# A change to a kernel

A Trainium2 kernel in raw Bass. Each change is traced through the code before it is run; then its result is given, and at the end why.

## The inputs

From the reference program:

~~~python
D_MODEL = 2048
BATCH = 1
SEQ = 256
DEPTH = 1
BRANCH_W = D_MODEL // 2
N_BRANCH = 3
RW_HEAD = 64
RW_HEADS = BRANCH_W // RW_HEAD
RW_DECAY_RANK = 64
RW_AAA_RANK = 64
RW_LN_EPS = 64e-5
RW_COLS = 4 * BRANCH_W + RW_DECAY_RANK + RW_AAA_RANK
SSD_HEAD = 64
SSD_HEADS = BRANCH_W // SSD_HEAD
SSD_GROUPS = 4
SSD_STATE = 128
SSD_CONV = 4
SSD_CHUNK = 128
SSD_XBC = BRANCH_W + 2 * SSD_GROUPS * SSD_STATE
SSD_COLS = BRANCH_W + SSD_XBC + SSD_HEADS
SSD_NORM_EPS = 1e-5
SC_CONV = 3
SC_COLS = 4 * BRANCH_W
GATE_COLS = N_BRANCH * D_MODEL
IN_COLS = RW_COLS + SSD_COLS + SC_COLS + GATE_COLS
NORM_EPS = 1e-6
kernel_name = "hybrid_rwkv7_mamba2_shortconv_gated_merge"
_drawn_inputs = setup_inputs
def setup_inputs(seed: int = 0) -> dict:
    key = jax.random.key(seed)
    ks = jax.random.split(key, 24)
    f32 = jnp.float32
    nrm = lambda k, shape, s: jax.random.normal(k, shape, f32) * s
    dt0 = jnp.exp(jax.random.uniform(ks[14], (DEPTH, SSD_HEADS), f32) * (np.log(0.1) - np.log(0.001)) + np.log(0.001))
    return {
        'x': nrm(ks[0], (BATCH, SEQ, D_MODEL), 1.0),
        'norm_w': 1.0 + nrm(ks[1], (DEPTH, D_MODEL), 0.05),
        'w_in': nrm(ks[2], (DEPTH, D_MODEL, IN_COLS), D_MODEL ** -0.5),
        'rw_mu': jax.random.uniform(ks[3], (DEPTH, RW_COLS), f32),
        'rw_w0': jax.random.uniform(ks[4], (DEPTH, BRANCH_W), f32, -6.0, 1.0),
        'rw_w2': nrm(ks[5], (DEPTH, RW_DECAY_RANK, BRANCH_W), 0.5 * RW_DECAY_RANK ** -0.5),
        'rw_a0': nrm(ks[6], (DEPTH, BRANCH_W), 0.5),
        'rw_a2': nrm(ks[7], (DEPTH, RW_AAA_RANK, BRANCH_W), 0.5 * RW_AAA_RANK ** -0.5),
        'rw_kk': 0.85 + nrm(ks[8], (DEPTH, BRANCH_W), 0.05),
        'rw_ka': 1.0 + nrm(ks[9], (DEPTH, BRANCH_W), 0.05),
        'rw_rk': nrm(ks[10], (DEPTH, RW_HEADS, RW_HEAD), 0.1),
        'rw_ln_w': 1.0 + nrm(ks[11], (DEPTH, BRANCH_W), 0.05),
        'rw_ln_b': nrm(ks[12], (DEPTH, BRANCH_W), 0.01),
        'ssd_conv_w': nrm(ks[13], (DEPTH, SSD_CONV, SSD_XBC), SSD_CONV ** -0.5),
        'ssd_conv_b': nrm(ks[15], (DEPTH, SSD_XBC), 0.01),
        'ssd_dt_bias': dt0 + jnp.log(-jnp.expm1(-dt0)),
        'ssd_a_log': jnp.log(jax.random.uniform(ks[16], (DEPTH, SSD_HEADS), f32, 1.0, 16.0)),
        'ssd_d': 1.0 + nrm(ks[17], (DEPTH, SSD_HEADS), 0.1),
        'ssd_norm_w': 1.0 + nrm(ks[18], (DEPTH, BRANCH_W), 0.05),
        'sc_conv_w': nrm(ks[19], (DEPTH, SC_CONV, BRANCH_W), SC_CONV ** -0.5),
        'w_branch': nrm(ks[20], (DEPTH, N_BRANCH, BRANCH_W, D_MODEL), BRANCH_W ** -0.5),
        'w_out': nrm(ks[21], (DEPTH, D_MODEL, D_MODEL), D_MODEL ** -0.5),
        'final_norm_w': 1.0 + nrm(ks[22], (D_MODEL,), 0.05),
    }
def setup_inputs(seed=0):
    import zlib
    import numpy as np
    out = dict(_drawn_inputs(seed))
    spreads = {}
    factors = {'rw_w2': 8.0,
     'rw_kk': 28.144,
     'rw_ka': 4.437,
     'rw_ln_w': 5.436,
     'rw_ln_b': 41.175,
     'ssd_conv_b': 8.0,
     'ssd_d': 2.846,
     'ssd_norm_w': 3.939}
    for name, (base, spread) in spreads.items():
        noise = np.random.default_rng([zlib.crc32(name.encode()), seed]).standard_normal(out[name].shape)
        drawn = base * np.exp(spread * noise) if base else spread * noise
        out[name] = __import__('jax').numpy.asarray(drawn.astype(out[name].dtype))
    for name, factor in factors.items():
        out[name] = (out[name] * factor).astype(out[name].dtype)
    return out
~~~

## The kernel

This version passes the check below. Parts that the changes do not touch are left out, as marked.

~~~python
from contextlib import ExitStack
import numpy as np
import concourse.bass as bass
from concourse import mybir
F32 = mybir.dt.float32
F32R = mybir.dt.float32r
ALU = mybir.AluOpType
ACT = mybir.ActivationFunctionType
AX = mybir.AxisListType
P = 128
D = 2048
T = 256
W = 1024
KT = D // P
CT = W // P
NG, NS = 4, 128
RW0 = 0
RANKS = 4 * W
SSD0 = RANKS + 128
DT0 = SSD0 + 2 * W + 2 * NG * NS
# ... lines 21 to 24 left out
KC = 4
CW = 256
OW = 512
OUT_BANK = (2, 0, 2, 0)
X_BANK = (4, 5, 6, 7, 0, 1)
BLK = 16
CL = 64
NC = T // CL
CPB = P // CL
MU, W0, A0, KK, KA, RK, LNW, LNB, NW, SNW = 0, 33, 41, 49, 57, 65, 73, 81, 89, 105
ROWS0 = 113
CVW, CVB, SCW = 128, 192, 208
DTH, DTL, DTE = P + 16, P + 32, P + 48
ROWS1 = 104
# ... lines 39 to 44 left out
GATE_Q = 8
# ... lines 46 to 58 left out
def build_program(nc, x, norm_w, w_in, rw_mu, rw_w0, rw_w2, rw_a0, rw_a2, rw_kk, rw_ka, rw_rk, rw_ln_w, rw_ln_b,
# ... lines 60 to 62 left out
    with ctx:
# ... lines 64 to 77 left out
        xtok = o[:, :, :, :].rearrange("p b j t -> p b (j t)")
# ... lines 79 to 84 left out
        lots = sb("lots", [P, 44, T])
        def lot(a, n=1):
            return lots[:, a, :] if n == 1 else lots[:, a:a + n, :]
        def flat(a, n):
            return lots[:, a:a + n, :].rearrange("p a t -> p (a t)")
        sh = lot(0, 4)
        gg = lot(5)
        kd = lot(14)
        qq = lot(4, 4)
        bd = lot(8)
        kk, k2, kh, bv = (lot(n) for n in range(9, 13))
        nm = flat(9, 2).rearrange("p (b c e n) -> p b c e n", b=2, e=2, c=CPB)
# ... lines 97 to 102 stand in the diff
        xs2, xst = lot(19), lot(20).rearrange("p (b n) -> p b n", b=2)
        sga, ls = lot(21, 2), lot(23)
        seg = flat(21, 3).rearrange("p (e n) -> p e n", e=2)
        vt = lot(25).rearrange("p (b e n) -> p b e n", b=2, e=2)
        xx = flat(26, 2)
# ... lines 108 to 118 left out
        sol_n = lots[0:32, 32, :].rearrange("p (s t) -> p s t", s=BLK)
# ... lines 120 to 131 left out
        prm = sb("prm", [P, 256])
# ... lines 133 to 136 left out
        ident = sb("ident", [P, P])
        mask4 = flat(0, 2).rearrange("p (a t) -> p a t", a=4)
        m16s = lot(2)[:, 0:P]
        mask64 = sb("mask64", [P, 4, CL])
        m16c = sb("m16c", [P, CL])
        m16b = lot(13)[:, 0:P]
        par = sb("par", [P, 2, BLK])
        id32 = sb("id32", [P, 32])
        head1 = sb("head1", [P, P])
        ones = sb("ones", [P, P])
        centre = sb("centre", [P, P])
# ... lines 148 to 152 left out
        rowst = sb("rowst", [P, 24])
# ... lines 154 to 157 left out
        zeros = sb("zeros", [P, 256 + NC * (CL + 1)])
        t1, g1 = (zeros[:, n * P:(n + 1) * P].rearrange("p (q n) -> p q n", q=4) for n in range(2))
        steps = zeros[:, 256:].rearrange("p (c t) -> p c t", c=NC)
# ... lines 161 to 166 left out
        dtc = sb("dtc", [16, 4])
# ... lines 168 to 171 left out
        ps = ctx.enter_context(nc.psum_tensor("ps", [P, 8, 512], F32))
# ... lines 173 to 181 left out
        by_tile = "a (r c) -> (a r) c"
        rows = [(MU, rw_mu.rearrange(by_tile, c=P)), (W0, rw_w0.rearrange(by_tile, c=P)),
                (A0, rw_a0.rearrange(by_tile, c=P)), (KK, rw_kk.rearrange(by_tile, c=P)),
                (KA, rw_ka.rearrange(by_tile, c=P)), (RK, rw_rk.rearrange("a (r e) c -> (a r) (e c)", e=2)),
                (LNW, rw_ln_w.rearrange(by_tile, c=P)), (LNB, rw_ln_b.rearrange(by_tile, c=P)),
                (NW, norm_w.rearrange(by_tile, c=P)), (SNW, ssd_norm_w.rearrange(by_tile, c=P)),
                (CVW, ssd_conv_w.rearrange("a k (r c) -> (a k r) c", c=P)),
                (CVB, ssd_conv_b.rearrange(by_tile, c=P)),
                (SCW, sc_conv_w.rearrange("a k (r c) -> (a k r) c", c=P))]
        x_in, prm_in, lora_in, dtp_in, dsk_in = (sem(n) for n in ("x_in", "prm_in", "lora_in", "dtp_in", "dsk_in"))
        first_x_in = [sem(f"first_x_in{b}") for b in range(4)]
        raw_in = [sem(f"raw_in{n}") for n in range(RING)]
# ... lines 194 to 208 stand in the diff
        def _(sp):
            for b in range(2):
                for h in range(2):
                    half = slice(h * 1024, h * 1024 + 1024)
                    sp.dma_start(xtok[:, b, half], x[0, b * P:(b + 1) * P, half]).then_inc(first_x_in[2 * b + h], 16)
            def slot_free(c):
                sp.wait_ge(lo_done, c - (RING - 1))
            def strip(c, cols, widths=(P, P), first=False, quarters=range(4)):
                for q in quarters:
                    if not first:
                        slot_free(c + q)
                    for at, c0, w in ((0, cols[0], widths[0]), (P, cols[1], widths[1])):
                        src = w_in[0, q * KC * P:(q + 1) * KC * P, bass.ds(c0, w)].rearrange("(k p) c -> p k c", p=P)
                        sp.dma_start(raw[:, q, :, at:at + w], src).then_inc(raw_in[q], 16)
            def block_chunk(c, slot, src):
                slot_free(c)
                for k in (1, 0):
                    sp.dma_start(raw_o[:, slot, k, :], src(k)).then_inc(raw_in[slot], 16)
# ... lines 227 to 236 stand in the diff
            load_lora(0)
            for n in range(4):
                c0 = SSD0 + 2 * W + n * 256
                strip(4 + 4 * n, (c0, c0 + P))
            strip(20, (W, 0))
            strip(24, (2 * W, 3 * W))
# ... lines 243 to 245 left out
            def main(j, last):
                c = PRE + j * ITER
                strip(c, (SSD0 + W + j * P, SSD0 + j * P))
                strip(c + 4, (SC0 + j * P, SC0 + W + j * P))
                cols = (SC0 + 2 * W + j * P, SC0 + 3 * W + j * P)
                strip(c + 8, cols, quarters=range(0, 1))
# ... lines 252 to 271 left out
            for n in range(3):
                br = 2 - n
                base = MAIN_END + n * 4 * GATES
                with sp.Fori(0, 4) as i:
                    for y in range(GATES):
                        def src(k):
                            if y < GATE_Q:
                                return w_in[0, (2 * y + k) * P:(2 * y + k + 1) * P, bass.ds(i * OW + (GATE0 + br * D), OW)]
                            kt = 2 * (y - GATE_Q) + k
# ... lines 281 to 283 left out
            for b in range(2):
                sp.dma_start(xtok[:, b, :], x[0, b * P:(b + 1) * P, :]).then_inc(x_in, 16)
            sp.dma_start(fnw, final_norm_w.rearrange("(a n) -> a n", a=1).broadcast_to([P, D])).then_inc(x_in, 16)
# ... lines 287 to 290 left out
            def store(b, lo, hi):
                sp.dma_start(out[0, b * P:(b + 1) * P, lo:hi], z[:, b, lo:hi]).then_inc(s["stored"], 16)
            sp.wait_ge(s["f_ok"], 1)
            store(0, 0, 512)
            sp.wait_ge(s["f_hi"], 1)
            store(0, 1024, D)
            sp.wait_ge(s["f_ok"], 2)
            store(0, 512, 1024)
            sp.wait_ge(s["f_ok"], 3)
            store(1, 0, 512)
            sp.wait_ge(s["f_hi"], 2)
            store(1, 1024, 1536)
            sp.wait_ge(s["f_ok"], 4)
            store(1, 512, 1024)
            sp.wait_ge(s["stored"], 7 * 16)
        @block.gpsimd
        def _(pool):
            gp = nc.gpsimd
# ... lines 309 to 313 left out
            gp.memset(eps3[:, 2:3], 1e-5).then_inc(s["const_z"], 1)
            pool.wait_ge(s["const_z"], 1)
# ... lines 316 to 319 left out
            for m, base in ((mask4[:, 0, :], -1), (mask4[:, 1, :], 0), (m16s, -1),
                            (causal[:, 0:P], 0), (causal[:, 256:384], 0)):
                gp.affine_select(out=m, in_=m, compare_op=ALU.is_ge, fill=0.0, base=base,
                                 pattern=[[1, P]], channel_multiplier=-1)
            h1 = head1[:].rearrange("p (e u) -> p e u", e=2)
            gp.affine_select(out=h1, in_=h1, compare_op=ALU.is_ge, fill=0.0, base=0,
                             pattern=[[-64, 2], [0, 64]], channel_multiplier=1).then_inc(s["const_z"], 1)
            pool.wait_ge(s["const_z"], 2)
            for m, n in ((mask4[:, 0, :], CPB), (mask4[:, 1, :], CPB), (m16s, 8), (m16b, 8)):
                v = m.rearrange("p (b u) -> p b u", b=n)
                gp.affine_select(out=v, in_=v, compare_op=ALU.is_ge, fill=0.0, base=0,
                                 pattern=[[-(P // n), n], [0, P // n]], channel_multiplier=1).then_inc(s["const_b"], 1)
            pool.wait_ge(s["const_b"], 4)
            v16 = m16b.rearrange("p (b u) -> p b u", b=8)
            gp.affine_select(out=v16, in_=v16, compare_op=ALU.is_ge, fill=0.0, base=BLK - 1,
                             pattern=[[BLK, 8], [0, BLK]], channel_multiplier=-1)
# ... lines 336 to 341 stand in the diff
                gp.tensor_tensor(kh, kk, krin, ALU.mult).then_inc(s["kh_ok"], 1)
            def main(j, last):
                pool.wait_ge(s["kh_ok"], j + 1)
                pool.wait_ge(s["sig_wa"], j + 1)
                gp.tensor_tensor(bv, kh, sga[:, 1, :], ALU.mult).then_inc(s["bv_ok"], 1)
                pool.wait_ge(tile_out, j * ITER_TILES + PRE_TILES + 6)
                gp.tensor_tensor(scx[:, 2:2 + T], scb[:, 1, :], scb[:, 2, :], ALU.mult).then_inc(s["sc_cx"], 1)
                if not last:
                    kk_unit(j + 1)
            pool.wait_ge(s["sc_mm"], NG)
            gp.memset(t64[:], 0.0).then_inc(s["pad_z"], 1)
            kk_unit(0)
            with gp.Fori(0, CT - 1) as j:
# ... lines 355 to 358 left out
            for j in range(CT):
                last = gp.tensor_tensor(sqs[:, j, :], o[:, 1, j, :], o[:, 1, j, :], ALU.mult)
            last.then_inc(s["sq_ok"], 1)
            pool.wait_ge(s["sq_ok"], 1)
            gp.tensor_tensor(sqs[:, 0:8:2, :], sqs[:, 0:8:2, :], sqs[:, 1:8:2, :], ALU.add).then_inc(s["sq_ok"], 1)
# ... lines 364 to 369 stand in the diff
            sc.activation(rowst[:, 6:7], zeros[:, 0:1], ACT.Sqrt)
            for b in range(2):
                for h in range(2):
                    act.wait_ge(first_x_in[2 * b + h], 16)
                    at = b * D + h * 1024
                    sc.activation(work[:, at:at + 1024], xtok[:, b, h * 1024:h * 1024 + 1024], ACT.Square,
                                  accum_out=rowst[:, 8 + 2 * b + h:9 + 2 * b + h]).then_inc(s["x_sq"], 1)
                    if h == 0:
                        if b == 0:
                            act.wait_ge(s["const_z"], 1)
                        act.wait_ge(s["x_sq"], 3 * b + 1)
                        sc.activation(rowst[:, b:b + 1], rowst[:, 8 + 2 * b:9 + 2 * b], ACT.Identity, scale=1.0 / D,
# ... lines 382 to 388 stand in the diff
                    act.wait_ge(chunk_used, c - (RING - 1))
# ... lines 390 to 397 stand in the diff
                    act.wait_ge(tile_done, strip + 1)
                else:
                    act.wait_ge(chunk_used, strip * 4 + 4)
                sc.activation(dst, ps[:, bank + t, T:2 * T], ACT.Copy).then_inc(low_out, 1)
            def first_tap(ch, src, dst):
                sc.activation(dst, src[:, 0:T], ACT.Identity, scale=prm[:, bass.ds(ch + CVW, 1)],
                              bias=prm[:, bass.ds(ch + CVB, 1)]).then_inc(s["tap_ok"], 1)
            def low_shift(a, t, bank, strip):
                low(strip, t, bank, pq[:, ORDER[2 * a + t], 1:1 + T])
            def kept(j, w):
                act.wait_ge(tile_out, PRE_TILES + j * ITER_TILES - 3 + ORDER[w])
                sc.activation(qq[:, w, :], pq[:, w, 1:1 + T], ACT.Copy, scale=omm[:, bass.ds(j + w * CT, 1)]
                              ).then_inc(s["qq_ok"], 1)
            for k in range(KT):
                act.wait_ge(s["x_tr"], k + 1)
                sc.activation(hhi[:, k, :], ps[:, X_BANK[k % 6], 0:T], ACT.Copy,
# ... lines 414 to 419 stand in the diff
                sc.activation(ksq, sh[:, 1, :], ACT.Square, scale=prm[:, bass.ds(j + KK, 1)]).then_inc(s["kk_sq"], 1)
                sc.activation(kk, sh[:, 1, :], ACT.Copy, scale=prm[:, bass.ds(j + KK, 1)]).then_inc(s["kk_ok"], 1)
            def kk_root(j):
                act.wait_ge(s["kk_max"], j + 1)
                sc.activation(knrm, ksq, ACT.Sqrt).then_inc(s["kk_rt"], 1)
            def half_logits(j):
                act.wait_ge(s["lora_mm"], j + 1)
                sc.activation(tanhs[:, 0, :], A[:, 0:T], ACT.Tanh, scale=0.5, bias=halfb[:, bass.ds(j, 1)])
                sc.activation(tanhs[:, 1, :], C[:, 0:T], ACT.Tanh, scale=0.5,
                              bias=halfb[:, bass.ds(j + CT, 1)]).then_inc(s["tanh_wa"], 1)
                act.wait_ge(s["tanh_wa"], j + 1)
                sc.activation(sga, tanhs, ACT.Identity, scale=0.5, bias=eps3[:, 3:4]).then_inc(s["sig_wa"], 1)
            for c in range(PRE):
# ... lines 433 to 445 left out
                if c == 26:
                    act.wait_ge(s["dt_tr"], 1)
                    sc.activation(dat[:].rearrange("p w b h -> p (w b h)"), E[:, 0:64], ACT.Copy).then_inc(s["dat_ok"], 1)
                if c == 4:
                    act.wait_ge(s["const_m"], 1)
# ... lines 451 to 453 left out
                    sc.activation(dts[:, 0, :], ps[0:16, 3, T:2 * T], ACT.Identity, bias=dtc[:, 0:1]).then_inc(low_out, 1)
                    act.wait_ge(tile_out, 1)
                    sc.activation(qq[:, 0, :], pq[:, 0, 1:1 + T], ACT.Copy, scale=omm[:, 32:33]).then_inc(s["qq_ok"], 1)
                if c % 4 == 0 and 8 <= c <= 20:
# ... lines 458 to 462 left out
                    for t in range(2):
                        m = 2 * (c // 4 - 2) + t
                        act.wait_ge(tile_out, m + 3)
                        if m >= 2:
                            act.wait_ge(s["bc_ok"], m - 1)
                        first_tap(8 + m, (xp, xp2)[t], (cv, cv2)[t])
                    for t in range(2):
                        m = 2 * (c // 4 - 2) + t
                        act.wait_ge(s["bc_s"], 3 * m + 3)
                        sc.activation((cvt, cvt2)[t], (cv, cv2)[t], ACT.Tanh, scale=0.5).then_inc(s["bc_th"], 1)
# ... lines 473 to 475 left out
                    kept(0, 1)
                    kept(0, 0)
                if c == 23:
                    act.wait_ge(s["ranks_sh"], 1)
                    sc.activation(lr[0:64, :], lshift[0:64, :], ACT.Tanh)
# ... lines 481 to 487 stand in the diff
                    act.wait_ge(s["acs_ok"], 1)
                    act.dma_start(acs_d.rearrange("j (e t) -> (j e) t", e=2), acs[:]).then_inc(s["acs_st"], 16)
            def gate_split(n, i, y):
                base = MAIN_END + n * 4 * GATES
                split_hi(base + i * GATES + y, (base + y) % RING, (base + y) // RING + 1 + i * (GATES // RING))
            def sigmoids(n, i, first=False):
                if first:
                    act.wait_ge(tile_out, MAIN_TILES)
                for b in range(2):
# ... lines 497 to 501 left out
                    if not first:
                        act.wait_ge(s["gy_ok"], g - 1)
                    sc.activation(sgt[:, b, :], ps[:, 2 + b, :], ACT.Sigmoid).then_inc(tile_out, 1)
            def main(j, last):
# ... lines 506 to 511 left out
                for t in range(2 * (LAST + GATES) if last else SLOTS):
# ... lines 513 to 524 left out
                    if t == 0:
                        act.wait_ge(s["cum"], j + 1)
                        sc.activation(steps[:, :, 1:], ls.rearrange("p (c t) -> p c t", c=NC), ACT.Exp, scale=-EXP_M_HALF)
                        sc.activation(gg, ls, ACT.Exp, scale=EXP_M_HALF).then_inc(s["exps"], 1)
# ... lines 529 to 534 left out
                    if t == 26:
                        act.wait_ge(s["bon_ok"], j + 1)
                        sc.activation(bon, bon, ACT.Identity, bias=prm[:, bass.ds(j + LNB, 1)]).then_inc(s["bon_b"], 1)
# ... lines 538 to 543 left out
                    if t == 6:
# ... lines 545 to 547 left out
                        sc.activation(xx4[:, :, 0:4:3, :].rearrange("p b e n -> p e b n"), by_head(ps[:, 6:8, T + P:2 * T]),
                                      ACT.Copy).then_inc(s["vt_ok"], 1)
# ... lines 550 to 555 left out
                    if t == 10:
                        act.wait_ge(s["acb_in"], j * 16 + 16)
                        for e in range(2):
                            for b in range(2):
                                op = sc.activation(seg[:, e, b * T:(b * T + T) if b == 0 else 384],
                                                   acb[:, e, b * P:T], ACT.Relu, scale=-1.0,
                                                   bias=dat[:, 0, b, bass.ds(2 * j + e, 1)])
                        op.then_inc(s["seg_ok"], 1)
                        act.wait_ge(s["seg_ok"], j + 1)
                        sc.activation(seg, seg, ACT.Exp, scale=-1.0).then_inc(s["seg_e"], 1)
# ... lines 566 to 612 left out
                    if t == 28:
                        act.wait_ge(s["sc_f"], j + 1)
                        sc.activation(ohi[:, bass.ds(j, 1), :], scf.unsqueeze(1), ACT.Copy).then_inc(s["oc_hi"], 1)
# ... lines 616 to 624 left out
                    if t == V_VAR + 1:
                        act.wait_ge(s["var_mm"], j + 1)
                        sc.activation(nrm[:, 0:P], C[:, 0:P], ACT.Sqrt, scale=1.0 / 64, bias=eps3[:, 1:2])
                        for e in range(2):
                            op = sc.activation(nrm[side(e), P:T], B[side(1 - e), P:T], ACT.Sqrt, scale=1.0 / 64,
                                               bias=eps3[side(e), 1:2])
# ... lines 631 to 645 left out
            def split_merged(i):
                act.wait_ge(s["mt"], i + 1)
                src = ps[:, 4 + 2 * (i % 2):6 + 2 * (i % 2), :].rearrange("p a (k t) -> p (a k) t", k=2)
                sc.activation(hhi[:, 4 * i:4 * i + 4, :], src, ACT.Copy).then_inc(s["m_hi"], 1)
            for n in range(3):
                if n > 0:
# ... lines 652 to 654 left out
                    for half in range(2):
                        r = slice(4 * half, 4 * half + 4)
                        sc.activation(ohi[:, r, :], o[:, 2 - n, r, :], ACT.Copy).then_inc(s["osp_hi"], 1)
                def gates(i, tail=False, group_norm=False):
                    for y in range(GATES):
# ... lines 660 to 665 left out
                        if group_norm and y == 6:
                            for g in range(4):
                                act.wait_ge(s["gn_mm"], g + 1)
                                sc.activation(sqs[:, g, :], ps[:, 4 + g, 0:T], ACT.Sqrt, scale=1.0 / 256,
                                              bias=eps3[:, 2:3]).then_inc(s["gn_rt"], 1)
# ... lines 671 to 677 left out
            def outs(i, tail):
# ... lines 679 to 682 left out
                for b in range(1 if tail else 2):
                    act.wait_ge(s["out_ok"], i * 2 + (b + 1))
                    sc.activation(sqd[:, b, :], xtok[:, b, bass.ds(i * OW, OW)], ACT.Square,
                                  accum_out=rowst[:, bass.ds(i + (8 + 4 * b), 1)]).then_inc(s["f_sq"], 1)
            for i in range(3):
                outs(i, False)
            sc.activation(rowst[:, 6:7], eps3[:, 0:1], ACT.Sqrt)
            outs(3, True)
# ... lines 691 to 698 stand in the diff
            act.wait_ge(s["out_ok"], 8)
            sc.activation(sqd[:, 1, :], xtok[:, 1, 3 * OW:4 * OW], ACT.Square, accum_out=rowst[:, 15:16]).then_inc(s["f_sq"], 1)
            row_root(1)
            act.wait_ge(s["z_ok"], 8)
            for q in (2, 3):
                part = z[:, 1, q * OW:(q + 1) * OW]
                sc.activation(part, part, ACT.Copy, scale=rowst[:, 5:6]).then_inc(s["f_hi"], 1)
            act.wait_ge(s["f_hi"], 3)
            act.dma_start(out[0, P:2 * P, 3 * OW:D], z[:, 1, 3 * OW:D]).then_inc(s["stored"], 16)
        @block.vector
        def _(dve):
            v = nc.vector
            tt, ts, stt = v.tensor_tensor, v.tensor_scalar, v.scalar_tensor_tensor
            v.memset(zeros[:], 0.0).then_inc(s["zeros_z"], 1)
# ... lines 713 to 726 stand in the diff
                v.tensor_copy(st[i, :, e, :], ident[i, i].unsqueeze(1).broadcast_to([64, NC, 64]))
# ... lines 728 to 741 stand in the diff
            def split_lo_ranks(c):
                dve.wait_ge(hi_done, c + 1)
                tt(wlo[:, c, :, 0:P], raw[:, c, :, 0:P], whi[:, c, :, 0:P].bitcast(F32), ALU.subtract)
                tt(whi[:, c, :, DTL:DTE], raw[:, c, :, P:DTH], whi[:, c, :, P:DTH].bitcast(F32), ALU.subtract
                   ).then_inc(lo_done, 1)
            def fold(n, bank, dst, rows=P, half=None):
                dve.wait_ge(low_out, n + 1)
                tt(dst, ps[0:rows, bank, 0:T], dst if half is None else half, ALU.add).then_inc(tile_out, 1)
            def fold_shift(j, w, bank):
                fold(PRE_TILES + j * ITER_TILES - 4 + ORDER[w], bank, pq[:, w, 1:1 + T])
            def conv(done, at, ch, src, dst):
                for k in range(1, 4):
                    if k > 1:
                        dve.wait_ge(done, at + k - 1)
                    stt(dst, src[:, k:k + T], prm[:, bass.ds(ch + (CVW + 16 * k), 1)], dst, ALU.mult, ALU.add).then_inc(done, 1)
# ... lines 757 to 769 stand in the diff
                dve.wait_ge(s["qq_ok"], j * 4 + 2 + ORDER[w])
                stt(sh[:, w, :], pq[:, w, 0:T], prm[:, bass.ds(j + (MU + w * CT), 1)], qq[:, w, :], ALU.mult, ALU.add
                    ).then_inc(s["shifted"], 1)
            def kk_floor(j, bank):
                dve.wait_ge(s["kk_mm"], j + 1)
                ts(ksq[:, 0:P], B[:, 0:P], 1e-24, None, ALU.max)
                for e in range(2):
                    op = ts(ksq[side(e), P:T], ps[side(1 - e), bank, T:T + P], 1e-24, None, ALU.max)
                op.then_inc(s["kk_max"], 1)
            def kk_recip(j):
                dve.wait_ge(s["kk_rt"], j + 1)
                v.reciprocal(krin, knrm).then_inc(s["kk_rin"], 1)
            def decays(j):
                dve.wait_ge(s["sig_wa"], j + 1)
                v.tensor_tensor_scan(ls, restart[:], sga[:, 0, :], 0.0, ALU.mult, ALU.add).then_inc(s["cum"], 1)
            for c in range(PRE):
# ... lines 786 to 796 left out
                if c == 4:
                    dve.wait_ge(low_out, 2)
                    tt(dts[:, 2, :], ps[DTL - P:DTE - P, 3, 0:T], dts[:, 0, :], ALU.add).then_inc(s["dt_lo"], 1)
                    fold(0, 2, pq[:, 0, 1:1 + T])
                    dve.wait_ge(s["dt_lo"], 1)
                    fold(1, 3, dts[:, 0, :], 16, half=dts[:, 2, :])
                    dve.wait_ge(s["qq_ok"], 1)
                    stt(lshift, pq[:, 0, 0:T], prm[:, MU + 32:MU + 33], qq[:, 0, :], ALU.mult, ALU.add
                        ).then_inc(s["ranks_sh"], 1)
                    dve.wait_ge(tile_out, 2)
                    stt(dts[:, 1, :], dts[:, 0, :], -1.0, dts[:, 0, :], ALU.mult, ALU.max).then_inc(s["dt_v"], 1)
                if c % 4 == 0 and 8 <= c <= 20:
# ... lines 809 to 815 left out
                    for t in range(2):
                        m = 2 * (c // 4 - 2) + t
                        dve.wait_ge(s["bc_th"], m + 1)
                        stt(bc[:, m, :], (cvt, cvt2)[t], 1.0, (cv, cv2)[t], ALU.add, ALU.mult).then_inc(s["bc_ok"], 1)
                    dve.wait_ge(s["bc_ok"], 2 * (c // 4) - 2)
# ... lines 821 to 824 left out
                if c == 24:
                    fold_shift(0, 1, 0)
                    fold_shift(0, 0, 1)
                    for g in range(NG):
                        dve.wait_ge(s["sc_mm"], g + 1)
                        tt(scm[:, g, :], ps[:, 4 + g, 0:384], causal[:], ALU.mult).then_inc(s["scm_ok"], 1)
                if c == 23:
                    dve.wait_ge(s["dt_e"], 1)
                    ts(dts[:, 3, :], dts[:, 2, :], 1.0, None, ALU.add).then_inc(s["dt_v"], 1)
                    dve.wait_ge(s["dt_v"], 2)
                    stt(dts[:, 1, :], dts[:, 3, :], -1.0, dts[:, 2, :], ALU.add, ALU.subtract).then_inc(s["dt_v"], 1)
                    v.reciprocal(dts[:, 5, :], dts[:, 3, :]).then_inc(s["dt_v"], 1)
                    dve.wait_ge(s["dt_v"], 4)
                    dve.wait_ge(s["dt_v"], 3)
                    tt(dts[:, 2, :], dts[:, 1, :], dts[:, 5, :], ALU.mult).then_inc(s["dt_v"], 1)
                    dve.wait_ge(s["dt_v"], 5)
                    dve.wait_ge(s["dt_l"], 1)
                    tt(dts[:, 1, :], dts[:, 4, :], dts[:, 2, :], ALU.subtract).then_inc(s["dt_v"], 1)
# ... lines 843 to 849 stand in the diff
                                         ALU.mult, ALU.add).then_inc(s["acs_ok"], 1)
            def gate_split(n, i, y):
                base = MAIN_END + n * 4 * GATES
                split_lo(base + i * GATES + y, (base + y) % RING)
            def gated(n, i):
                for b in range(2):
# ... lines 856 to 862 left out
                    if n == 0:
                        tt(m, sgt[:, b, :], ps[:, b, :], ALU.mult).then_inc(s["gy_ok"], 1)
                    else:
                        tt(gy[:, b, :], sgt[:, b, :], ps[:, b, :], ALU.mult).then_inc(s["gy_ok"], 1)
                        dve.wait_ge(s["gy_ok"], g + 1)
                        tt(m, m, gy[:, b, :], ALU.add).then_inc(s["mg_ok"], 1)
            def main(j, last):
# ... lines 870 to 874 left out
                def scores():
                    both = ps[:, 4:6, :].rearrange("p e (b a t) -> p e b a t", b=2, a=4)
                    dve.wait_ge(s["score_mm"], j + 1)
                    tt(adt[:].rearrange("p (b e) t -> p e b t", b=2), both[:, :, :, 2, :],
                       m16c[:].unsqueeze(1).unsqueeze(1).broadcast_to([P, 2, 2, CL]), ALU.mult).then_inc(s["adt_ok"], 1)
# ... lines 880 to 886 left out
                def solve_step(k):
# ... lines 888 to 893 left out
                    tt(prod, n.unsqueeze(2).broadcast_to([32, 2, k, k]), x, ALU.mult).then_inc(s["sol_p"], 1)
                    dve.wait_ge(s["sol_p"], j * 9 + k)
                    v.tensor_reduce(sol_t8[:, :, 33 * r + 1:33 * r + 1 + k], prod, AX.X, ALU.add).then_inc(s["sol_r"], 1)
                def solve_corner(k):
# ... lines 898 to 906 left out
                    v.tensor_reduce(dst, prod, AX.X, ALU.add).then_inc(s["sol_r"], 1)
# ... lines 908 to 912 left out
                for t in range(2 * (LAST + GATES) if last else SLOTS):
# ... lines 914 to 917 left out
                    if t == 0:
                        dve.wait_ge(s["kh_ok"], j + 1)
                        ts(k2, sga[:, 1, :], -1.0, col(KA), ALU.add, ALU.mult).then_inc(s["ka_t"], 1)
                        dve.wait_ge(s["ka_t"], j + 1)
                        stt(k2, k2, 1.0, sh[:, 1, :], ALU.add, ALU.mult).then_inc(s["k2_ok"], 1)
# ... lines 923 to 1067 left out
                    if t == 32:
                        dve.wait_ge(s["var_rt"], j + 1)
                        v.reciprocal(rin, nrm).then_inc(s["ln_v"], 1)
# ... lines 1071 to 1073 left out
                    if t == 34:
                        dve.wait_ge(s["ln_v"], j * 3 + 1)
                        tt(yo, yc, rin, ALU.mult).then_inc(s["ln_v"], 1)
                        dve.wait_ge(s["ln_v"], j * 3 + 2)
                        dve.wait_ge(s["bon_b"], j + 1)
                        stt(yo, yo, col(LNW), bon, ALU.mult, ALU.add).then_inc(s["ln_v"], 1)
# ... lines 1080 to 1089 left out
            def split_merged(i):
                r = slice(4 * i, 4 * i + 4)
                dve.wait_ge(s["m_hi"], i + 1)
                src = ps[:, 4 + 2 * (i % 2):6 + 2 * (i % 2), :].rearrange("p a (k t) -> p (a k) t", k=2)
                tt(hlo[:, r, :], src, hhi[:, r, :].bitcast(F32), ALU.subtract).then_inc(s["m_lo"], 1)
            for n in range(3):
# ... lines 1096 to 1101 left out
                def gates(i, tail=False, group_norm=False):
                    for y in range(GATES):
# ... lines 1104 to 1106 left out
                        if group_norm and 8 <= y:
                            g = y - 8
                            dve.wait_ge(s["gn_rt"], g + 1)
                            v.reciprocal(sqs[:, 4 + g, :], sqs[:, g, :]).then_inc(s["gn_r"], 1)
# ... lines 1111 to 1125 left out
            def outs(i, tail):
# ... lines 1127 to 1131 left out
                def residual(b):
                    if b == 0:
                        dve.wait_ge(s["out_mm"], i + 1)
                    else:
                        dve.wait_ge(chunk_used, i * 8 + (GATE_END + 8))
                    tt(xtok[:, b, cols], ps[:, OUT_BANK[i] + b, :], xtok[:, b, cols], ALU.add).then_inc(s["out_ok"], 1)
                def weighted(b):
                    dve.wait_ge(s["out_ok"], i * 2 + (b + 1))
                    tt(z[:, b, cols], xtok[:, b, cols], fnw[:, cols], ALU.mult).then_inc(s["z_ok"], 1)
# ... lines 1141 to 1149 stand in the diff
                if not tail:
                    residual(0)
                    residual(1)
                    weighted(0)
                    weighted(1)
# ... lines 1155 to 1158 left out
                dve.wait_ge(s["z_ok"], 7)
# ... lines 1160 to 1164 left out
                dve.wait_ge(s["z_ok"], 8)
# ... lines 1166 to 1170 left out
        def _(pe):
            mm, tr = nc.tensor.matmul, nc.tensor.transpose
            pe.wait_ge(s["zeros_z"], 1)
            for n in range(4):
                mm(ps[:, 4 + n % 2, :], zeros[:, 0:P], zeros[:, 0:512], start=True, stop=True)
            pe.wait_ge(s["const_z"], 2)
# ... lines 1177 to 1191 stand in the diff
            def triple(bank, wcol, slot, k, kt, first, last, ready=lambda: None):
                mm(ps[:, bank, :], whi[:, slot, k, wcol], hx[:, kt].rearrange("p a t -> p (a t)"), start=first, stop=False,
                   skip_group_check=True)
                ready()
                return mm(ps[:, bank, 0:T], wlo[:, slot, k, wcol], hhi[:, kt, :], start=False, stop=last,
                          skip_group_check=True)
            def half_chunk(c, slot, q, t, bank, ready=lambda: None):
                if t == 0:
                    pe.wait_ge(lo_done, c + 1)
                for k in range(KC):
                    kt = q * KC + k
                    op = triple(bank + t, slice(t * P, t * P + P), slot, k, kt, kt == 0, kt == 4 * KC - 1,
# ... lines 1204 to 1208 left out
            def norm_and_logits(j, bank):
                for h in range(2):
                    for e in range(2):
                        op = mm(ps[side(e ^ h), bank if h else 5, h * T:h * T + P], head1[side(e), side(e)],
# ... lines 1213 to 1215 left out
                mm(A[:, 0:T], lorat[0:64, 0, :], lr[0:64, :], start=True, stop=True)
                mm(C[:, 0:T], lorat[64:128, 1, :], lr[64:128, :], start=True, stop=True).then_inc(s["lora_mm"], 1)
            for c in range(PRE):
                strip, q = c // 4, c % 4
                if strip == 0:
                    pe.wait_ge(lo_done, c + 1)
                    for k in range(KC):
                        kt = c * KC + k
                        pe.wait_ge(s["h_lo"], kt + 1)
                        op = triple(2, slice(0, P), c, k, kt, kt == 0, kt == KT - 1)
                        if kt == KT - 1:
                            op.then_inc(tile_done, 1)
                        op = mm(ps[0:DTE - P, 3, :], whi[:, c, k, P:DTE], hx[:, kt].rearrange("p a t -> p (a t)"),
# ... lines 1229 to 1238 stand in the diff
                        pe.wait_ge(tile_out, 2 * (strip - 2) + t + 1)
                    half_chunk(c, c % RING, q, t, 2 * ((strip + 1) % 2))
                if c == 22:
                    for g in range(NG):
                        pe.wait_ge(s["bc_ok"], 8)
                        bg, cg = bc[:, g, :], bc[:, NG + g, :]
                        mm(ps[:, 4 + g, 0:T], bg[:, 0:P], cg, start=True, stop=True)
                        mm(ps[:, 4 + g, T:384], bg[:, P:T], cg[:, P:T], start=True, stop=True).then_inc(s["sc_mm"], 1)
                if c == 25:
                    pe.wait_ge(s["acs_ok"], 1)
                    pe.wait_ge(s["scm_ok"], 4)
                    for w, src in enumerate((acs[:], dts[:, 5, :])):
                        for b in range(2):
                            op = tr(E[:, (2 * w + b) * 16:(2 * w + b + 1) * 16], src[:, b * P:(b + 1) * P], ident[0:16, 0:16])
                    op.then_inc(s["dt_tr"], 1)
                    pe.wait_ge(s["lr_ok"], 1)
                    pe.wait_ge(s["const_o"], 2)
                    pe.wait_ge(s["kk_sq"], 1)
                    norm_and_logits(0, 6)
            def gate_half(n, i, y, b, first=False):
# ... lines 1259 to 1278 left out
                for k in range(2):
                    kt = 2 * q + k
# ... lines 1281 to 1287 left out
            def merged_by_channel(i):
                pe.wait_ge(s["mg_ok"], 8 + 2 * i + 2)
                if i >= 2:
                    pe.wait_ge(s["m_lo"], i - 1)
# ... lines 1292 to 1295 left out
                op.then_inc(s["mt"], 1)
            def main(j, last):
# ... lines 1298 to 1300 left out
                def scores():
                    for b in range(2):
                        for m, src in ((0, kd), (1, bd)):
                            for e in range(2):
                                r = side(e)
                                for c in range(CPB):
                                    u = slice(CL * c, CL * c + CL)
                                    at = b * T + m * P
# ... lines 1309 to 1509 left out
            def outs(i):
# ... lines 1511 to 1513 left out
                for y, b in order:
# ... lines 1515 to 1525 left out
                    for k in range(2):
                        kt = 2 * y + k
# ... lines 1528 to 1556 left out
~~~

## The check

Each version is built for the chip and then run in the instruction-level simulator with its race detector on. The run must end, and the outputs must be finite and agree with the reference within bounds. A version can fail by a data race, a semaphore race, a deadlock, NaN or inf, wrong values, a read of memory that it has not written, or a refusal by the build. The simulator fills memory that was never written with NaN and refuses most reads of bytes that still belong to an earlier tile. The race detector takes semaphore waits and drains, with what follows from them, as order. Queue order serves between TensorE's matmuls and transposes, except in the row-tile case below; on another engine it does not order a compute instruction's write after an earlier compute instruction's read, whatever the distance. It also counts as data races, when nothing orders them, two engines on one PSUM bank and 32-partition quadrant, reads included; two matmuls from different row tiles of one tiling mode into one bank and quadrant; and two Pool instructions in which different Q7 cores both read or both write the same 16 partitions, the cores being counted from each operand's start partition. A wait on an engine's compute instruction covers its earlier compute instructions. Most reads of SBUF or PSUM bytes last written under another tensor's name are refused, padding included.

## Change 1, to the kernel above

~~~diff
--- before.py
+++ after.py
@@ -97,6 +97,7 @@
         dts = lots[0:16, 9:15, :]
         ksq, nrm, rin, bon = (lot(n) for n in range(13, 17))
         lshift = lot(15)
+        nrow = lots[0:16, 31, 0:P]
         prow = lot(16).rearrange("p (a c) -> p a c", a=2)
         kr = flat(17, 2).rearrange("p (b w t) -> p b w t", b=2, w=2)
         tanhs = lot(19, 2)
@@ -194,15 +195,15 @@
         hi_done, lo_done, chunk_used = sem("hi_done"), sem("lo_done"), sem("chunk_used")
         tile_done, tile_out, y_done = sem("tile_done"), sem("tile_out"), sem("y_done")
         low_out = sem("low_out")
-        names = """zeros_z f_sum z_ok pad_z const_z const_b const_m const_o prm_t prm_ok prm_d x_sq x_rt x_rs x_n x_tr h_hi h_lo ranks_sh lr_ok
-            bc_s bc_th bc_ok sc_mm scm_ok dt_lo dt_v dt_e dt_l dt_ae acs_ok
+        names = """zeros_z f_sum z_ok pad_z const_z const_b const_m const_o norm_in prm_t prm_ok prm_d x_sq row_rt row_rs x_n x_np x_tr h_hi h_lo ranks_sh lr_ok
+            bc_s bc_th bc_ok sc_mm scm_ok dt_lo dt_v dt_e dt_l  acs_ok
             dt_tr dat_ok shifted qq_ok halved tap_ok lora_mm tanh_wa sig_wa cum exps kk_ok kk_sq kk_mm kk_max kk_rt kk_rin
             kh_ok ka_t k2_ok rk_ok rk_mm bon_ok bon_b bv_ok prod_ok tr_vk vt_ok kdbd_ok score_mm score_ok adt_ok
             ad_ok n_in sol_p sol_r sol_tr t_in tx_ok p1_mm p1_ok d_mm t1_ok t64_ok
             xv_mm xv_ok g_mm g_ok h_mm h_ok uw_mm uw_ok yz_mm yz_ok z_in nm_mm
             nm_ok state_mm state_ok y_mm yc_ok ysq_ok var_mm var_rt ln_v oa_ok sc_cx sc_s sc_b sc_f oc_hi oc_ok x_s xs_ok z2_ok x_tr2 xst_ok
             acs_st acb_in seg_ok seg_e seg_g yb_mm ob_d ob_ok sq_ok gn_mm gn_rt gn_r gn_ok osp_hi osp_lo gy_ok
-            mg_ok mt m_hi m_lo out_mm out_ok f_sq f_act f_rs f_ok f_hi stored"""
+            mg_ok mt m_hi m_lo out_mm out_ok f_sq   f_ok f_hi stored"""
         s = {n: sem(n) for n in names.split()}
         block = ctx.enter_context(nc.Block())
         @block.sync
@@ -227,10 +228,10 @@
             def load_lora(j):
                 sp.dma_start(lorat[0:64, 0, :], rw_w2[0, :, bass.ds(j * P, P)]).then_inc(lora_in, 16)
                 sp.dma_start(lorat[64:128, 1, :], rw_a2[0, :, bass.ds(j * P, P)]).then_inc(lora_in, 16)
-            strip(0, (RANKS, DT0), (P, 16), first=True, quarters=range(0, 1))
+            strip(0, (RANKS, DT0), (P, 16), first=True, quarters=range(0, 2))
             for r0, src in rows[6:]:
                 sp.dma_start(prow[r0 % P:r0 % P + src.shape[0], r0 // P, :], src).then_inc(prm_in, 16)
-            strip(0, (RANKS, DT0), (P, 16), first=True, quarters=range(1, 4))
+            strip(0, (RANKS, DT0), (P, 16), first=True, quarters=range(2, 4))
             sp.dma_start(dtc[:, 0:1], ssd_dt_bias.rearrange("a h -> h a"), allow_slow_non_contiguous=True).then_inc(dtp_in, 16)
             sp.dma_start(dtc[:, 1:2], ssd_a_log.rearrange("a h -> h a"), allow_slow_non_contiguous=True).then_inc(dtp_in, 16)
             sp.wait_ge(s["const_z"], 2)
@@ -336,6 +337,9 @@
             gp.affine_select(out=h1, in_=h1, compare_op=ALU.is_ge, fill=0.0, base=63,
                              pattern=[[64, 2], [0, 64]], channel_multiplier=-1)
             gp.memset(restart[:].rearrange("p (c u) -> p c u", u=CL)[:, :, 0:1], 0.0).then_inc(s["const_m"], 1)
+            pool.wait_ge(s["row_rs"], 2)
+            rest = xtok[:, 1, 6 * P:D]
+            gp.tensor_scalar(rest, rest, rowst[:, 5:6], None, ALU.mult).then_inc(s["x_np"], 1)
             def kk_unit(j):
                 pool.wait_ge(s["kk_ok"], j + 1)
                 pool.wait_ge(s["kk_rin"], j + 1)
@@ -364,6 +368,7 @@
         @block.scalar
         def _(act):
             sc = nc.scalar
+            act.dma_start(nrow, norm_w.rearrange(by_tile, c=P)).then_inc(s["norm_in"], 16)
             for r0, src in rows[:6]:
                 act.dma_start(prow[r0 % P:r0 % P + src.shape[0], r0 // P, :], src).then_inc(prm_in, 16)
             act.wait_ge(s["zeros_z"], 1)
@@ -382,7 +387,7 @@
                                       bias=eps3[:, 0:1]).then_inc(s["x_sq"], 1)
                 act.wait_ge(s["x_sq"], 3 * b + 3)
                 sc.activation(rowst[:, 2 + b:3 + b], rowst[:, 9 + 2 * b:10 + 2 * b], ACT.Sqrt, scale=1.0 / D,
-                              bias=rowst[:, b:b + 1]).then_inc(s["x_rt"], 1)
+                              bias=rowst[:, b:b + 1]).then_inc(s["row_rt"], 1)
             def split_hi(c, slot, use, width=CW, first=False):
                 act.wait_ge(raw_in[slot], use * 32)
                 if not first:
@@ -390,8 +395,7 @@
                 sc.activation(whi[:, slot, :, 0:width], raw[:, slot, :, 0:width], ACT.Copy).then_inc(hi_done, 1)
             split_hi(0, 0, 1, P + 16, first=True)
             act.wait_ge(s["prm_t"], 1)
-            sc.activation(prm[:, 0:ROWS0], ps[:, 3, 0:ROWS0], ACT.Copy)
-            sc.activation(prm[:, P:P + ROWS1], ps[:, 3, P:P + ROWS1], ACT.Copy).then_inc(s["prm_ok"], 1)
+            sc.activation(prm[:, NW:NW + KT], ps[:, 3, 0:KT], ACT.Copy).then_inc(s["prm_ok"], 1)
             act.wait_ge(s["prm_ok"], 1)
             def low(strip, t, bank, dst):
                 if t == 0:
@@ -414,6 +418,9 @@
                               scale=prm[:, NW + k:NW + k + 1]).then_inc(s["h_hi"], 1)
                 if k in (3, 7, 11):
                     split_hi(1 + k // 4, 1 + k // 4, 1, P + 16, first=True)
+            act.wait_ge(s["prm_t"], 2)
+            sc.activation(prm[:, 0:ROWS0], ps[:, 6, 0:ROWS0], ACT.Copy)
+            sc.activation(prm[:, P:P + ROWS1], ps[:, 6, P:P + ROWS1], ACT.Copy).then_inc(s["prm_ok"], 1)
             act.wait_ge(s["prm_d"], 1)
             def kk_scale(j):
                 act.wait_ge(s["shifted"], j * 4 + 1)
@@ -481,7 +488,7 @@
                     sc.activation(lr[64:128, :], lshift[64:128, :], ACT.Copy).then_inc(s["lr_ok"], 1)
                     act.wait_ge(s["dt_v"], 1)
                     sc.activation(dts[:, 2, :], dts[:, 1, :], ACT.Exp, scale=-1.0).then_inc(s["dt_e"], 1)
-                    sc.activation(dtc[:, 2:3], dtc[:, 1:2], ACT.Exp).then_inc(s["dt_ae"], 1)
+                    sc.activation(dtc[:, 2:3], dtc[:, 1:2], ACT.Exp).then_inc(s["dt_e"], 1)
                     act.wait_ge(s["dt_v"], 2)
                     sc.activation(dts[:, 4, :], dts[:, 3, :], ACT.Ln).then_inc(s["dt_l"], 1)
                 if c == 25:
@@ -691,8 +698,8 @@
             def row_root(b):
                 act.wait_ge(s["f_sum"], b + 1)
                 sc.activation(rowst[:, 2 + b:3 + b], rowst[:, b:b + 1], ACT.Sqrt, scale=1.0 / D, bias=eps3[:, 0:1]
-                              ).then_inc(s["f_act"], 1)
-                act.wait_ge(s["f_rs"], b + 1)
+                              ).then_inc(s["row_rt"], 1)
+                act.wait_ge(s["row_rs"], b + 3)
             row_root(0)
             act.wait_ge(s["z_ok"], 7)
             sc.activation(z[:, 0, 1024:D], z[:, 0, 1024:D], ACT.Copy, scale=rowst[:, 4:5]).then_inc(s["f_hi"], 1)
@@ -713,14 +720,17 @@
             for t in (pq[:], st[:], xp[:], xp2):
                 v.memset(t, 0.0)
             v.memset(scx[:], 0.0).then_inc(s["zeros_z"], 1)
-            def token_scale(b):
-                dve.wait_ge(s["x_rt"], b + 1)
-                v.reciprocal(rowst[:, 4 + b:5 + b], rowst[:, 2 + b:3 + b]).then_inc(s["x_rs"], 1)
-                dve.wait_ge(s["x_rs"], b + 1)
-                for at, w in ((0, 2 * P), (2 * P, 4 * P), (6 * P, 10 * P)):
-                    part = xtok[:, b, at:at + w]
-                    ts(part, part, rowst[:, 4 + b:5 + b], None, ALU.mult).then_inc(s["x_n"], 1)
-            token_scale(0)
+            def row_factor(b):
+                dve.wait_ge(s["row_rt"], b + 1)
+                v.reciprocal(rowst[:, 4 + b:5 + b], rowst[:, 2 + b:3 + b]).then_inc(s["row_rs"], 1)
+                dve.wait_ge(s["row_rs"], b + 1)
+            def scale_rows(b, at, w):
+                part = xtok[:, b, at:at + w]
+                ts(part, part, rowst[:, 4 + b:5 + b], None, ALU.mult).then_inc(s["x_n"], 1)
+            row_factor(0)
+            scale_rows(0, 0, 2 * P)
+            scale_rows(0, 2 * P, 4 * P)
+            scale_rows(0, 6 * P, 10 * P)
             dve.wait_ge(s["const_m"], 1)
             for e in range(2):
                 i = slice(64 - 64 * e, 128 - 64 * e)
@@ -728,14 +738,8 @@
             own, other = (slice(n * CL, n * CL + CL) for n in range(2))
             tt(m16c[:], m16s[:, own], m16s[:, other], ALU.add)
             tt(mask64[:, 3, :], mask4[:, 1, own], mask4[:, 1, other], ALU.add)
-            tt(mask64[:, 0:2, :], mask4[:, 0:2, own], mask4[:, 0:2, other], ALU.add).then_inc(s["const_o"], 1)
-            dve.wait_ge(s["const_o"], 1)
-            tt(mask64[:, 2, :], mask64[:, 0, :], m16c[:], ALU.subtract)
-            stt(centre[:], head1[:], -1.0 / 64, ident[:], ALU.mult, ALU.add)
-            v.tensor_reduce(id32[:], ident[:].rearrange("p (a n) -> p n a", a=4), AX.X, ALU.add)
-            v.tensor_reduce(par[:].rearrange("p h u -> p (h u)"), m16b.rearrange("p (a n) -> p n a", a=4), AX.X, ALU.add
-                            ).then_inc(s["const_o"], 1)
-            token_scale(1)
+            row_factor(1)
+            scale_rows(1, 0, 2 * P)
             def split_lo(c, slot):
                 dve.wait_ge(hi_done, c + 1)
                 tt(wlo[:, slot, :, :], raw[:, slot, :, :], whi[:, slot, :, :].bitcast(F32), ALU.subtract).then_inc(lo_done, 1)
@@ -757,13 +761,23 @@
             dve.wait_ge(s["const_z"], 1)
             split_lo_ranks(0)
             dve.wait_ge(s["prm_ok"], 1)
-            v.memset(steps[:, :, 0:1], 1.0)
             for k in range(KT):
                 dve.wait_ge(s["h_hi"], k + 1)
                 stt(hlo[:, k, :], ps[:, X_BANK[k % 6], 0:T], prm[:, NW + k:NW + k + 1], hhi[:, k, :].bitcast(F32),
                     ALU.mult, ALU.subtract).then_inc(s["h_lo"], 1)
+                if k == 0:
+                    scale_rows(1, 2 * P, 4 * P)
                 if k in (3, 7, 11):
                     split_lo_ranks(1 + k // 4)
+            v.memset(steps[:, :, 0:1], 1.0)
+            tt(mask64[:, 0:2, :], mask4[:, 0:2, own], mask4[:, 0:2, other], ALU.add).then_inc(s["const_o"], 1)
+            dve.wait_ge(s["const_o"], 1)
+            tt(mask64[:, 2, :], mask64[:, 0, :], m16c[:], ALU.subtract)
+            stt(centre[:], head1[:], -1.0 / 64, ident[:], ALU.mult, ALU.add)
+            v.tensor_reduce(id32[:], ident[:].rearrange("p (a n) -> p n a", a=4), AX.X, ALU.add)
+            v.tensor_reduce(par[:].rearrange("p h u -> p (h u)"), m16b.rearrange("p (a n) -> p n a", a=4), AX.X, ALU.add
+                            ).then_inc(s["const_o"], 1)
+            dve.wait_ge(s["prm_ok"], 2)
             ts(omm[:], prm[:, MU:MU + 33], -1.0, 1.0, ALU.mult, ALU.add)
             ts(halfb[:], prm[:, W0:W0 + 16], 0.5, None, ALU.mult).then_inc(s["prm_d"], 1)
             def shift(j, w):
@@ -843,7 +857,7 @@
                     dve.wait_ge(s["dt_v"], 6)
                     stt(dts[:, 5, :], dts[:, 0, :], 0.0, dts[:, 1, :], ALU.max, ALU.add).then_inc(s["dt_v"], 1)
                     dve.wait_ge(s["dt_v"], 7)
-                    dve.wait_ge(s["dt_ae"], 1)
+                    dve.wait_ge(s["dt_e"], 2)
                     ts(dts[:, 3, :], dts[:, 5, :], dtc[:, 2:3], -1.0, ALU.mult, ALU.mult).then_inc(s["dt_v"], 1)
                     dve.wait_ge(s["dt_v"], 8)
                     v.tensor_tensor_scan(acs[:], ones[0:16, 0:1].broadcast_to([16, T]), dts[:, 3, :], 0.0,
@@ -1141,9 +1155,9 @@
                 def row_scale(b):
                     dve.wait_ge(s["f_sq"], 7 + b)
                     v.tensor_reduce(rowst[:, b:b + 1], rowst[:, 8 + 4 * b:12 + 4 * b], AX.X, ALU.add).then_inc(s["f_sum"], 1)
-                    dve.wait_ge(s["f_act"], b + 1)
-                    v.reciprocal(rowst[:, 4 + b:5 + b], rowst[:, 2 + b:3 + b]).then_inc(s["f_rs"], 1)
-                    dve.wait_ge(s["f_rs"], b + 1)
+                    dve.wait_ge(s["row_rt"], b + 3)
+                    v.reciprocal(rowst[:, 4 + b:5 + b], rowst[:, 2 + b:3 + b]).then_inc(s["row_rs"], 1)
+                    dve.wait_ge(s["row_rs"], b + 3)
                 def scaled(b, q):
                     part = z[:, b, q * OW:(q + 1) * OW]
                     ts(part, part, rowst[:, 4 + b:5 + b], None, ALU.mult).then_inc(s["f_ok"], 1)
@@ -1177,15 +1191,18 @@
             def x_tile(k, b):
                 return tr(ps[:, X_BANK[k % 6], b * P:(b + 1) * P], xtok[:, b, k * P:(k + 1) * P], ident[:])
             def scaled_rows(b, k):
-                if k in (0, 2, 6):
+                if b == 1 and k == 6:
+                    pe.wait_ge(s["x_np"], 1)
+                elif k in (0, 2, 6):
                     pe.wait_ge(s["x_n"], 3 * b + (0, 2, 6).index(k) + 1)
             for k in range(6):
                 scaled_rows(0, k)
                 x_tile(k, 0)
-            pe.wait_ge(prm_in, 13 * 16)
-            tr(ps[:, 3, 0:ROWS0], prow[0:ROWS0, 0, :], ident[0:ROWS0, 0:ROWS0])
-            tr(ps[:, 3, P:P + ROWS1], prow[0:ROWS1, 1, :], ident[0:ROWS1, 0:ROWS1]).then_inc(s["prm_t"], 1)
-            for k in range(6):
+            pe.wait_ge(s["norm_in"], 16)
+            tr(ps[:, 3, 0:KT], nrow, ident[0:KT, 0:KT]).then_inc(s["prm_t"], 1)
+            for n in range(3):
+                mm(ps[:, 2, :], zeros[:, 0:P], zeros[:, 0:512], start=True, stop=True)
+            for k in range(2):
                 scaled_rows(1, k)
                 x_tile(k, 1).then_inc(s["x_tr"], 1)
             pe.wait_ge(s["prm_ok"], 1)
@@ -1229,10 +1246,19 @@
                                 start=kt == 0, stop=kt == KT - 1)
                         if k == KC - 1:
                             op.then_inc(chunk_used, 1)
+                        if kt == 0:
+                            for n in range(2, 6):
+                                scaled_rows(1, n)
+                                x_tile(n, 1).then_inc(s["x_tr"], 1)
                         if kt + 6 < KT:
                             scaled_rows(1, kt + 6)
                             x_tile(kt + 6, 0)
                             x_tile(kt + 6, 1).then_inc(s["x_tr"], 1)
+                    if q == 3:
+                        pe.wait_ge(prm_in, 13 * 16)
+                        mm(ps[:, 6, 0:ROWS0], prow[0:ROWS0, 0, :], ident[0:ROWS0, 0:ROWS0], start=True, stop=True)
+                        mm(ps[:, 6, P:P + ROWS1], prow[0:ROWS1, 1, :], ident[0:ROWS1, 0:ROWS1], start=True, stop=True
+                           ).then_inc(s["prm_t"], 1)
                     continue
                 for t in range(2):
                     if q == 0 and strip >= 2:
~~~

### Trace

**Step 1, inventory by hunk.**
- `nrow`: view of `lots`, slot 31, partitions 0 to 15, 128 columns.
- Names: adds `norm_in row_rt row_rs x_np`; drops `x_rt x_rs dt_ae f_act f_rs`.
- SP: ranks quarters 0 and 1 go before the `prow` loads, 2 and 3 after.
- Pool: `tensor_scalar` on `xtok[:, 1, 6P:D]`, inc `x_np`.
- ACT: DMA into `nrow`; `row_rt`; first `prm` copy is only NW columns from bank 3; full copy from bank 6 after the h loop; second `dt_e`; `row_root` on `row_rt/row_rs`.
- DVE: `row_factor`/`scale_rows`; masks, `par`, and the `steps` memset move behind the h loop; wait `prm_ok` 2; `dt_e` 2; `row_rt/row_rs` at b+3.
- PE: `x_np` wait; `nrow` transpose into bank 3; three dummy matmuls into bank 2; x tiles 2 to 5 of b=1 inside chunk 0; parameter matmuls into bank 6 after chunk 3.

**Step 2, `nrow` path.** `norm_w` as (16, 128) fits 16 partitions by 128 columns. PE waits `norm_in` 16 before `tr(ps[:, 3, 0:KT], nrow, ident[0:KT, 0:KT])`, giving [128, 16]. ACT copies `ps[:, 3, 0:KT]` to `prm[:, NW:NW+16]` after `prm_t` 1. Bank 3 is next written at kt=0 behind PE's `prm_ok` 1, so no meeting there. Can another early writer touch slot 31? `work` and `xp2` are defined in omitted lines; the printed views put nothing there. That stays unresolved.

**Step 3, row scaling counts.** `row_rt` 1 and 2 come from ACT's two Sqrt instructions, the second behind `x_sq` 6, hence after all Squares of `xtok`. DVE's reciprocals give `row_rs` 1, 2. `x_n`: b=0 gives 1, 2, 3; `scale_rows(1, 0, 2P)` gives 4; columns 2P to 6P give 5. PE asks 4 for k=0, 5 for k=2, and `x_np` for k=6. Tiles 6 to 15 of b=0 need `x_n` 3, covered by the earlier wait for 4. Pool covers 6P to D, DVE 0 to 6P: disjoint and complete. Pool's `row_rs` 2 also orders it after the x DMA and both Square reads. Both operands are SBUF with an fp32 [P,1] scalar, and GPSIMD is barred from PSUM.

**Step 4, does the start deadlock?** Pool increments `const_m` before it waits `row_rs` 2; DVE waits `const_m` before `row_factor(1)`. No cycle. PE emits `x_tr` 1 and 2, then at kt=0 waits `lo_done` 1 and `h_lo` 1. ACT needs `x_tr` 1 for `h_hi` 1; DVE follows with `h_lo` 1, then `scale_rows(1, 2P, 4P)` making `x_n` 5. PE runs the kt=0 products, then tiles 2 to 5 (`x_tr` 3 to 6) and tile 6 (`x_tr` 7). ACT at k=2 needs `x_tr` 3, now available. At k=3 ACT does `split_hi(1)` and DVE `split_lo_ranks(1)`, before PE wants `lo_done` 2 at kt=4. Middle trip kt=8: `h_lo` 9, then tile 14. Last tile: kt=9 emits tile 15, `x_tr` 16. `lo_done` 4 comes from k=11. All close.

**Step 5, x banks.** Banks for k=0 to 5 are 4, 5, 6, 7, 0, 1. While tiles 2 to 5 go to 6, 7, 0, 1, ACT or DVE can read bank 5 for k=1; bank 4 has been released by `h_lo` 1. Tile 6 goes to bank 4 after that wait. Generally tile kt+6 reuses the bank released by `h_lo` kt+1, and that count also implies the ACT read through `h_hi`.

**Step 6, parameter matmuls.** `mm(ps[:, 6, 0:ROWS0], prow[0:ROWS0, 0, :], ident[...])`: K=113, M=128, N=113 gives the transpose; the second has K=104, N=104. The row lists fill 0 to 112 and 0 to 103 with no hole, and 13 DMAs match `13 * 16`. Each `start=True` clears bits, not data, so the first half survives. Bank 6 last held tile 14, read by `h_lo` 15; PE has waited `h_lo` 16. The next printed bank 6 user is c=22 with g=2, behind `bc_ok` 8, which follows ACT's copy.

**Step 7, rewriting `prm`.** The full ACT copy overwrites NW columns that both engines read as scalars. Is a late reader possible? ACT waits `prm_t` 2, which follows PE's wait `h_lo` 16; that covers DVE's reads and, through `h_hi` 16, ACT's. `omm` and `halfb` wait `prm_ok` 2, and ACT's later parameter uses wait `prm_d`. PE's `prm_ok` 1 needs only the first copy's effect on bank 3. `prow` is slot 16, read later than before; its printed later writer as `bon` is in `main`.

**Step 8, `zeros` and the dummies.** The three matmuls read `zeros[:, 0:512]`, which overlaps `steps` from column 256. An early `memset(steps[:, :, 0:1], 1.0)` would collide. It now sits after the k loop, and DVE has `h_hi` 16 by then, which needs `x_tr` increments issued after the dummies; a PE compute instruction's increment covers earlier PE compute work. Bank 2 is overwritten by the `start` matmul on PE in order.

**Step 9, delayed masks.** `mask4` is slots 0 and 1, `m16s` slot 2, `m16b` slot 13; they alias `sh`, `ksq` and `dts`. DVE waits `const_o` 1 after the `mask4` reads and before `shift` writes `sh`. ACT writes `dts` and `ksq` only after `prm_d`, whose increment follows the `par` reduce. `mask64[:, 2]` reads `mask64[:, 0]` and `m16c` behind `const_o` 1. PE's `const_o` 2 at c=25 still has its producer.

**Step 10, merged semaphores.** `dt_e`: both increments are ACT, first the `dts` Exp, second the `dtc` Exp; DVE waits 1 and later 2, each for the proper one. At the tail ACT adds `row_rt` 3 and 4 after `f_sum`, DVE waits b+3, then adds `row_rs` 3 and 4, and ACT waits b+3. Each semaphore has one incrementing engine, and Pool's wait for 2 cannot see 3 first. The net count falls by one.

**Step 11, SP order.** `raw_in[q]` still receives two DMAs per quarter, 32 each; only issue order changes, so the ACT waits at `use * 32` hold.

**Step 12, weighing.** No printed line gives a failure. The riskiest new access is ACT's overwrite of `prm` in use, closed by PE's `h_lo` 16 ahead of `prm_t` 2. The remaining doubt is slot 31 against the omitted views, which would appear as a race. The forecast is a pass.

Verdict before the run: it passes the check (chance of passing: 82 in 100).

### Result

The version passed the check. It also gave the right result on a Trainium2 chip.

## Why change 1 passed

A near version failed with a data race:

~~~text
RaceCondition: Single-core race (core 0)
WRITE(zeros) without proper synchronization with prior op READ(zeros) which is PE instruction #14, but this WRITE is only synchronized with PE instructions through #11.
Prior Instruction I-4020 :  PE Matmult out=[dt.float32@ps_set+1024:[[4096, 128], [1, 512]]] in=[dt.float32@zeros_set:[[516, 128], [1, 512]], dt.float32@zeros_set:[[516, 128], [1, 128]]] start_tensor_calc=True stop_tensor_calc=True tile_size=(128, 128) tile_position=(0, 0) 
Current Instruction I-2574 : DVE Memset wait:S[prm_ok]>=1 out=[dt.float32@zeros_set+256:[[516, 128], [65, 4]]] mode=Const constant=1065353216 
~~~

From that version to this one:

~~~diff
--- before.py
+++ after.py
@@ -762,5 +762,4 @@
             split_lo_ranks(0)
             dve.wait_ge(s["prm_ok"], 1)
-            v.memset(steps[:, :, 0:1], 1.0)
             for k in range(KT):
                 dve.wait_ge(s["h_hi"], k + 1)
@@ -771,4 +770,5 @@
                 if k in (3, 7, 11):
                     split_lo_ranks(1 + k // 4)
+            v.memset(steps[:, :, 0:1], 1.0)
             tt(mask64[:, 0:2, :], mask4[:, 0:2, own], mask4[:, 0:2, other], ALU.add).then_inc(s["const_o"], 1)
             dve.wait_ge(s["const_o"], 1)
~~~

The place most easily broken is `zeros`. Three added matmuls read `zeros[:, 0:512]`, and `steps` begins at column 256 of that tensor. `v.memset(steps[:, :, 0:1], 1.0)` writes columns 256, 321, 386 and 451, all inside the read range.

In the near version the memset followed only `dve.wait_ge(s["prm_ok"], 1)`. That count comes from ACT after `prm_t` 1, which PE raises on the `nrow` transpose, before the three matmuls. Four warm-up matmuls, six `x_tile` calls and that transpose make 11 PE instructions, and the three matmuls are 12 to 14. The message agrees: the read is PE #14 and the write is ordered only through #11.

Here the memset stands after the k loop. `dve.wait_ge(s["h_hi"], k + 1)` rests on ACT's `x_tr` wait, and every `x_tr` increment is issued after the three matmuls. The rule comes from the check: a wait on an engine's compute instruction covers its earlier compute instructions, but not its later ones.

The kernel before the change had the memset at the early place safely: it had no such matmuls between `prm_t` and the x tiles, so `prm_ok` covered the warm-up reads.

This version passed the simulator, and its result on the chip was right. The near version on a chip: not run.

The trace in hindsight. The forecast was right. Step 8 decided it: it named the overlap from column 256, said an early memset "would collide", and closed it through `h_hi` 16 and `x_tr`. Step 12 instead ranked the `prm` overwrite as the riskiest access, though the near version shows the memset was the place that broke. Step 2 rested on left-out lines for slot 31; the pass settles that doubt for this program in the simulator. Recounted: `x_n` 4 and 5, `x_tr` 3 to 7, rows 113 and 104, 13 parameter DMAs, and five semaphore names dropped against four added.

To carry over. When filler matmuls are added that read a shared constant tensor, check each later write into any view of that tensor, and whether its wait rests on a PE increment issued after those matmuls rather than before them.
